# A change to a kernel

A Trainium2 kernel in raw Bass. Each change is traced through the code before it is run; then its result is given, and at the end why.

## The inputs

From the reference program:

~~~python
D_MODEL = 1024
BATCH = 1
SEQ = 256
DEPTH = 2
DEC_BATCH = 8
DEC_SEQ = 8
PAST_LEN = 2048
PAGE_SIZE = 128
HEAD_DIM = 64
ROT_DIM = HEAD_DIM // 4
ROPE_THETA = 500000.0
DIL_PAIRS = ((128, 1), (512, 4), (2048, 16))
N_GROUPS_A = 3
HEADS_PER_GROUP_A = 4
A_OUT = HEADS_PER_GROUP_A * HEAD_DIM
N_HEADS_B = 8
N_KV_B = 2
GQA_B = N_HEADS_B // N_KV_B
WINDOW_B = 128
B_Q = N_HEADS_B * HEAD_DIM
B_KV = N_KV_B * HEAD_DIM
IN_COLS = N_GROUPS_A * 3 * A_OUT + B_Q + 2 * B_KV + 2 * D_MODEL
D_FF = ((8 * D_MODEL // 3 + 127) // 128) * 128
BLK = 128
NORM_EPS = 1e-6
NEG = -1e30
SCALE = HEAD_DIM ** -0.5
kernel_name = "hybrid_dilated_sinkgqa_macaron_decode_step"
_drawn_inputs = setup_inputs
def setup_inputs(seed: int = 0) -> dict:
    key = jax.random.key(seed)
    ks = iter(jax.random.split(key, 24))
    f32 = jnp.float32
    def nrm(shape, scale):
        return jax.random.normal(next(ks), shape, f32) * scale
    def gain(shape):
        return 1.0 + 0.05 * jax.random.normal(next(ks), shape, f32)
    inp = {}
    inp["x_prompt"] = nrm((BATCH, SEQ, D_MODEL), 1.0)
    inp["x_sample"] = nrm((DEC_BATCH, DEC_SEQ, D_MODEL), 1.0)
    inp["cache_a1"] = nrm((DEPTH, DEC_BATCH, min(DIL_PAIRS[0][0], PAST_LEN), 2, HEADS_PER_GROUP_A, HEAD_DIM), 1.0)
    inp["cache_a2"] = nrm((DEPTH, DEC_BATCH, min(DIL_PAIRS[1][0], PAST_LEN), 2, HEADS_PER_GROUP_A, HEAD_DIM), 1.0)
    inp["cache_a3"] = nrm((DEPTH, DEC_BATCH, min(DIL_PAIRS[2][0], PAST_LEN), 2, HEADS_PER_GROUP_A, HEAD_DIM), 1.0)
    inp["cache_b"] = nrm((DEPTH, DEC_BATCH, min(WINDOW_B, PAST_LEN), 2, N_KV_B, HEAD_DIM), 1.0)
    inp["norm_ffn1"] = gain((DEPTH, D_MODEL))
    inp["ffn1_gate"] = nrm((DEPTH, D_MODEL, D_FF), D_MODEL ** -0.5)
    inp["ffn1_up"] = nrm((DEPTH, D_MODEL, D_FF), D_MODEL ** -0.5)
    inp["ffn1_down"] = nrm((DEPTH, D_FF, D_MODEL), D_FF ** -0.5)
    inp["norm_mix"] = gain((DEPTH, D_MODEL))
    inp["w_in"] = nrm((DEPTH, D_MODEL, IN_COLS), D_MODEL ** -0.5)
    inp["sinks"] = nrm((DEPTH, N_HEADS_B), 0.5)
    inp["w_branch_a"] = nrm((DEPTH, A_OUT, D_MODEL), A_OUT ** -0.5)
    inp["w_branch_b"] = nrm((DEPTH, B_Q, D_MODEL), B_Q ** -0.5)
    inp["w_out"] = nrm((DEPTH, D_MODEL, D_MODEL), D_MODEL ** -0.5)
    inp["norm_ffn2"] = gain((DEPTH, D_MODEL))
    inp["ffn2_gate"] = nrm((DEPTH, D_MODEL, D_FF), D_MODEL ** -0.5)
    inp["ffn2_up"] = nrm((DEPTH, D_MODEL, D_FF), D_MODEL ** -0.5)
    inp["ffn2_down"] = nrm((DEPTH, D_FF, D_MODEL), D_FF ** -0.5)
    inp["norm_final"] = gain((D_MODEL,))
    return inp
def setup_inputs(seed=0):
    import zlib
    import numpy as np
    out = dict(_drawn_inputs(seed))
    spreads = {}
    factors = {'sinks': 8.0}
    for name, (base, spread) in spreads.items():
        noise = np.random.default_rng([zlib.crc32(name.encode()), seed]).standard_normal(out[name].shape)
        drawn = base * np.exp(spread * noise) if base else spread * noise
        out[name] = __import__('jax').numpy.asarray(drawn.astype(out[name].dtype))
    for name, factor in factors.items():
        out[name] = (out[name] * factor).astype(out[name].dtype)
    return out
~~~

## The kernel

This version passes the check below. Parts that the changes do not touch are left out, as marked.

~~~python
from contextlib import ExitStack
import numpy as np
import concourse.bass as bass
from concourse import mybir
F32 = mybir.dt.float32
F32R = mybir.dt.float32r
ALU = mybir.AluOpType
ACT = mybir.ActivationFunctionType
P = 128
DEPTH = 2
D = 1024
SEQ = 256
NB, NT = 8, 8
TOK = SEQ + NB * NT
HD = 64
KD = D // P
F = ((8 * D // 3 + 127) // 128) * 128
KF = F // P
DILS = ((128, 1), (512, 4), (2048, 16))
NG = len(DILS)
SCALE = HD ** -0.5
EPS = 1e-6
NEG = -1e30
HALF = 32
CT = 13
WIN = 128
UT = 8
RAW = 4
RING = 4
DN_TILES = (6, 5, 6, 5)
DN_K0 = (0, 6, 11, 17)
BR_TILES = 6
W_OUT_AHEAD = 6
N_IN = 40
U_GU = (0, 132)
U_DN = (44, 176)
U_IN, U_BR, U_WO = 76, 116, 124
NU = 208
LOADS = (("x", 0), ("a", 0), ("x", 1), ("a", 1), ("x", 2), ("b", 0), ("x", 3), ("b", 1), ("w", 2), ("w", 3))
XPARTS = 4
LOAD_AFTER = {("b", 0): 0, ("b", 1): 1, ("w", 2): 2}
YPARTS = ((0, 3), (3, 5), (5, 7), (7, 8))
HALF_UNIT = UT // 2 * P
START_RUNS = ((0, (0, 1)), (0, (2, 3)), (1, (0, 1, 2, 3)), (0, (4, 5)), (1, (4, 5)), (0, (6, 7)), (1, (6, 7)))
WARM = 20
TILE_C = 80
R_GU, R_DN = (0, 68), (44, 112)
R_BR, R_WO = 52, 60
NR = 120
COLS = [("q", _g, _c) for _c in range(2) for _g in range(NG)]
# ... lines 51 to 55 left out
KV_UNITS = [u for u, c in enumerate(COLS) if c[0] in "kv"]
K_UNITS = [u for u in KV_UNITS if COLS[u][0] == "k"]
QK_UNITS = [u for u, c in enumerate(COLS) if c[0] in "qk"]
G_UNITS = [u for u, c in enumerate(COLS) if c[0] in ("ga", "gb")]
def qk_slot(kind, g, c):
    if g == 3:
        return 0 if kind == "k" else 1 + c
    return (5 if kind == "q" else 11) + 2 * g + c
def v_slot(g, c):
    return 6 if g == 3 else 2 * g + c
ITEMS = [("A", 0, 0), ("A", 0, 1), ("A", 1, 0), ("A", 1, 1), ("SA", 0, 0), ("SA", 1, 0)]
ITEMS += [("B", _c, _t) for _c in range(2) for _t in range(2)] + [("SB", 0, 0)]
NI = len(ITEMS)
SA0 = ITEMS.index(("SA", 0, 0))
SINKED = [i for i, _i in enumerate(ITEMS) if _i[0] in ("B", "SB")]
KV_RING = 5
KST = 3
T1 = 3
QK_GATES, QK_GATE0 = 12, 5
ROWS_LATER = 3
N_KV = 4 * CT
K_FULL = (0, CT, CT + 1)
N_QM = CT + 2
BLOCKS = (((0, 0), (0, 1), (1, 0), (2, 0)), ((1, 1), (2, 1), (0, 0), (0, 1)))
NBK = 4
def tokens(parity):
    return slice(parity, SEQ, 2)
BEATS = {10: "S0", 12: "T0 S1", 15: "T1 O0 S2", 18: "T2 O1 S3", 21: "T3 O2 S4", 24: "T4 O3 S5",
         26: "T5 O4 S6", 28: "T6 O5 S7", 30: "T7 O6 S8", 32: "T8 O7 S9", 34: "T9 O8 S10", 36: "T10 O9", 38: "O10"}
TILES = {10: 4, 12: 4, 15: 5, 18: 5, 21: 4, 23: 4, 26: 4, 28: 4, 30: 5, 32: 4, 34: 4, 36: 5}
FILL_Q = 6
# ... lines 87 to 110 left out
        for _ in range(TILES.get(u, 0)):
# ... lines 112 to 125 left out
INNER_ROWS = {}
STEPS = mixer_steps()
OUT_ORDER = [n for _k, n in STEPS if _k == "W"]
S_EVENTS = [n for _k, n in STEPS if _k == "S" and ITEMS[n][0] != "SA"]
T_EVENTS = [n for _k, n in STEPS if _k == "T"]
assert len(OUT_ORDER) == NI and len([_k for _k, _n in STEPS if _k in "KV"]) == N_KV
def before(kind, step):
    return sum(k == kind for k, _ in STEPS[:STEPS.index(step)])
def cache_load_places():
    at, last = {}, 0
    for kind, n in STEPS:
        if kind == "U":
            last = n
        if kind in ("K", "V"):
            at[n] = last
    return [8 + n for n in range(KV_RING)] + [min(at[n - KV_RING] + 7, 55) for n in range(KV_RING, N_KV)]
KV_PLACE = cache_load_places()
C_COS, C_SIN = 0, TOK
C_MA = 2 * TOK
C_MB = C_MA + NG * SEQ
C_SA = C_MB + SEQ
N_SA = NG * (P + HALF)
C_SB = C_SA + N_SA
N_SB = P + HALF
C_ID = C_SB + N_SB
N_C = C_ID + P
def constants():
# ... lines 153 to 156 left out
    pos = np.concatenate([np.arange(SEQ), np.tile(2048 + np.arange(NT), NB)]).astype(np.float32)
# ... lines 158 to 184 left out
BK_KV = 2
BK_ROWS = 6
BK_S = 3
BK_T = 5
BK_O = 7
BK_DN = 4
BK_WO = 5
BK_BR = ((3, 4), (0, 1))
def build(nc, a):
    ctx = ExitStack()
    with ctx:
        def sb(name, shape, dt=F32, where=ctx):
            return where.enter_context(nc.sbuf_tensor(name, shape, dt))
        def sem(name):
            return ctx.enter_context(nc.semaphore(name))
        const = sb("const", [P, N_C])
        ones = sb("ones", [P, P])
# ... lines 202 to 210 left out
        rms = sb("rms", [P, TOK])
        rinv = sb("rinv", [P, TOK])
        raw = sb("raw", [P, RAW, UT * P])
        whi = sb("whi", [P, RING, UT * P], F32R)
        wlo = sb("wlo", [P, RING, UT * P], F32R)
# ... lines 216 to 252 left out
            mhi = sb("mhi", [P, KD, TOK], F32R, out_mem)
            mlo = sb("mlo", [P, KD, TOK], F32R, out_mem)
            ma = sb("ma", [P, 2, TOK], F32, out_mem)
            mb = sb("mb", [P, 2, TOK], F32, out_mem)
        qm = qm_mem[:, 0:4 * N_QM * 6 * NT].rearrange("p (b j n) -> p b j n", b=4, j=N_QM)
        sh = sq[:, 0, :]
        sq0, xg = wide, wide
        pm = qm_mem[:, :].rearrange("p (f b i n) -> p f b i n", f=2, b=4, i=CT)
        ps = ctx.enter_context(nc.psum_tensor("ps", [P, 8, 512], F32))
# ... lines 262 to 269 left out
        spread = sem("spread")
# ... lines 271 to 273 left out
        whi_done = sem("whi_done")
        wlo_done = sem("wlo_done")
        unit_used = sem("unit_used")
        taken = sem("taken")
# ... lines 278 to 281 left out
        xhi_done = sem("xhi_done")
# ... lines 283 to 318 left out
        s_pts = sem("s_pts")
        s_new = sem("s_new")
        s_pv = sem("s_pv")
        s_ohi = sem("s_ohi")
        s_olo = sem("s_olo")
        mab_done = sem("mab_done")
        mhi_done = sem("mhi_done")
        mlo_done = sem("mlo_done")
        y_done = sem("y_done")
        copy_out = sem("copy_out")
        y_out = sem("y_out")
        block = ctx.enter_context(nc.Block())
        ident = const[:, C_ID:C_ID + P]
        def at(v):
            return bass.ds(v, 1)
        def plain(eng):
            eng.sem_inc(passed, 1)
        def gate(k):
            return qk[:, QK_GATE0 + k, :] if k < QK_GATES else gate_mem[:, k - QK_GATES, :]
        def segments(i):
            kind, _, t = ITEMS[i]
            return {"B": (P * (t + 1), 4), "A": (NBK * P, 2), "SB": (N_SB, 4), "SA": (N_SA, 1)}[kind]
        def segment(i, s):
            w = segments(i)[0]
            return e[:, s * w:(s + 1) * w]
        def out_place(i, o):
            kind, c, t = ITEMS[i]
            if kind == "B":
                return (o[:, 2 + 2 * c:4 + 2 * c, t * P:(t + 1) * P],
                        ps[:, BK_O, 0:2 * P].rearrange("p (c n) -> p c n", c=2))
            if kind == "A":
                return o[:, c, tokens(t)], ps[:, BK_O, 0:P]
            return (o[:, 2:6, SEQ:TOK].rearrange("p c (b n) -> p b c n", b=NB),
                    ps[:, BK_O, 0:2 * P].rearrange("p (b c n) -> p b c n", b=NB, c=4))
        def out_halves(half, hh, o):
            r = slice(HD * hh, HD * (hh + 1))
            s0 = SEQ + HALF * half
            src = ps[r, BK_O, 0:2 * (P + 2 * NT)].rearrange("p (c n) -> p c n", c=2)[:, :, 0:P]
            src = src.rearrange("p c (b x) -> p c b x", b=4)[:, :, :, NT * hh:NT * (hh + 1)]
            return o[r, 0:2, s0:s0 + HALF].rearrange("p c (b n) -> p c b n", b=4), src
        def skips_first_rows(u):
            kind, g, _ = COLS[u]
            return kind == "k" and g in (0, 3)
        def new_rows(g, c):
            return vnew[HALF * g:HALF * (g + 1), :, c * P:(c + 1) * P] if g < NG else vnb[:, :, :]
        def new_place(first, count):
            return BK_T + 1, slice(first * P, (first + count) * P)
        def score_wait(eng, L, i):
            eng.wait_ge(s_scores, L * len(S_EVENTS) + S_EVENTS.index(i) + 1)
        def transposed(i):
            return T_EVENTS.index(i) + 1
        def wait_item_out(eng, L, i):
            eng.wait_ge(s_pv, L * NI + OUT_ORDER.index(i) + 1)
        def k_stores(s):
            return len(K_UNITS[s::KST])
        def kvc_wait(eng, L, n):
            s = n % KV_RING
            per_layer = (N_KV - s + KV_RING - 1) // KV_RING
            eng.wait_ge(kvc_in[s], (L * per_layer + n // KV_RING + 1) * 16)
        def strided(ap, offset, dims):
            return bass.AP(tensor=ap.tensor, offset=ap.offset + offset, ap=[list(ap.ap[0])] + [list(d) for d in dims])
        @block.sync
        def _(sp):
# ... lines 382 to 390 left out
            def load_at(L, base, i, step, s, src, tiles):
                sp.wait_ge(wlo_done, L * NU + i * step + base + s + 1)
                sp.dma_start(raw[:, (base + s) % RAW, 0:tiles * P], src).then_inc(raw_in[(base + s) % RAW], 16)
            def one(ap):
                return ap.rearrange("o p n -> (o p) n")
            def ffn_loads(L, f):
                wg, wu, wd = (a[f"ffn{f + 1}_{k}"] for k in ("gate", "up", "down"))
                def group(i, copy):
                    for s in range(4):
                        w = (wg, wu)[s % 2]
                        load_at(L, U_GU[f], i, 4, s, one(w[at(L * KF + 2 * i + s // 2), :, :]), UT)
                        if copy is not None:
                            rows = slice(s * P // 4, (s + 1) * P // 4)
                            sp.dma_start(one(big_o[at(L), at(copy), f, rows, :].rearrange("l b k n -> (l b) k n")),
                                         one(big[at(L), at(copy), f, rows, :].rearrange("l b k n -> (l b) k n")))\
                                .then_inc(copy_out, 16)
# ... lines 407 to 494 left out
            def vpre_b(L):
                return a["vcache_b"][at(L), :, :, :].rearrange("l p b f -> (l p) b f")
            for part, n in LOADS:
# ... lines 498 to 502 left out
                else:
                    w = (a["ffn1_gate"], a["ffn1_up"])[n % 2]
                    cols = {"a": slice(0, HALF_UNIT), "b": slice(HALF_UNIT, UT * P), "w": slice(0, UT * P)}[part]
                    sp.dma_start(raw[:, n, cols], w[n // 2, :, cols]).then_inc(half_in[n] if part == "a" else raw_in[n], 16)
            for L in range(DEPTH):
                ffn_loads(L, 0)
# ... lines 509 to 511 left out
                mixer_loads(L)
                ffn_loads(L, 1)
            for part in YPARTS:
                m = slice(*part)
                sp.wait_ge(y_done, m.stop)
                sp.dma_start(a["y"][:, m, :], x[:, m, :]).then_inc(y_out, 16)
            sp.wait_ge(y_out, 16 * len(YPARTS))
            sp.wait_ge(copy_out, 16 * DEPTH * (4 * 2 * NB + 2 * KD + 4 * 2))
            sp.wait_ge(v_out, DEPTH * 7 * 48)
            for n in range(KST):
                sp.wait_ge(kst_out[n], DEPTH * k_stores(n) * 32)
        @block.tensor
        def _(pe):
            def product(out, slot, tile, hi, lo, first, last):
                w0, w1 = (w[:, slot, tile * P:(tile + 1) * P] for w in (whi, wlo))
                pe.matmul(out, w0, hi, start=first, stop=False)
                pe.matmul(out, w0, lo, start=False, stop=False)
                return pe.matmul(out, w1, hi, start=False, stop=last)
            def sum_squares(n):
                pe.wait_ge(ssq_done, (n + 1) * (KD + 1))
                pe.matmul(ps[:, BK_O, 0:TOK], ones[:, :], ssq[:, :], start=True, stop=True).then_inc(ms_ready, 1)
            def first_units(L, base, norm, bank):
                outs = []
                for s in range(2):
                    pe.wait_ge(wlo_done, L * NU + base + s + RAW + 1)
                    outs.append(bank(s))
                    for k in range(KD - 1):
# ... lines 539 to 562 left out
                def gate_up(i, units):
                    for s in units:
                        pe.wait_ge(wlo_done, L * NU + i * 4 + U_GU[f] + s + RAW + 1)
                        pe.wait_ge(taken, L * NR + i * 4 + R_GU[f] + s + 1)
                        for k in range(KD):
                            mm = product(ps[:, s, 0:TOK], s, k, xhi[:, k, :], xlo[:, k, :], k == 0, k == KD - 1)
                        mm.then_inc(unit_used, 1)
                def unit_by_halves(s):
                    for k in range(KD):
                        if k == 0:
                            pe.wait_ge(half_lo, s + 1)
                        elif k == KD // 2:
                            pe.wait_ge(wlo_done, RAW + s + 1)
                        mm = product(ps[:, s, 0:TOK], s, k, xhi[:, k, :], xlo[:, k, :], k == 0, k == KD - 1)
                    mm.then_inc(unit_used, 1)
                def first_gate_up(s):
                    pe.wait_ge(taken, L * NR + R_GU[f] + s + 1)
                    return ps[:, s, 0:TOK]
                def down(i, first):
                    for o in range(2):
                        pe.wait_ge(taken, L * NR + i * 2 + R_DN[f] + o + RING - 1)
                        for s in range(4):
                            pe.wait_ge(wlo_done, L * NU + i * 8 + U_DN[f] + 4 * o + s + RAW + 1)
                            for n in range(DN_TILES[s]):
                                k = DN_K0[s] + n
                                if first and o == 0:
                                    pe.wait_ge(actlo_done, L * 2 * KF + f * KF + 2 + k + 1)
                                mm = product(ps[:, BK_DN + o, 0:TOK], s, n, act_hi[:, k, :], act_lo[:, k, :],
                                             k == 0, k == KF - 1)
                            mm.then_inc(unit_used, 1)
# ... lines 593 to 606 left out
            def mixer_products(L):
# ... lines 608 to 729 left out
                    def q(b, j, c):
                        return qm[:, b, j, 2 * NT * c:2 * NT * c + HALF]
# ... lines 732 to 755 left out
                def cached_values(n):
                    half, i = divmod(n - 2 * CT, CT)
                    kvc_wait(pe, L, n)
                    if half == 1 and i == 0:
                        pe.wait_ge(osb_done, L * 2 + 1)
                    for b in range(4):
                        mm = pe.matmul(ps[HALF * b:HALF * (b + 1), BK_KV, 2 * P * half:2 * P * (half + 1)],
                                       pm[:, half, b, i, :],
                                       kvc[:, n % KV_RING, 2 * P * b:2 * P * (b + 1)],
                                       start=False, stop=i == CT - 1, skip_group_check=True)
                    mm.then_inc(kvc_used, 1)
                def output_rows(i):
                    pe.wait_ge(osb_done, L * 2 + ITEMS[i][1] + 1)
                    pe.wait_ge(s_olo, L * NI + OUT_ORDER.index(i))
                    for c in range(2):
                        mm = pe.transpose(ps[:, BK_O, c * P:(c + 1) * P], osb[:, c * P:(c + 1) * P], ident)
                    mm.then_inc(s_pv, 1)
# ... lines 773 to 794 left out
                for kind, n in STEPS:
                    if kind == "U" and n == 0:
                        first_units(L, U_IN, L * 3 + 1, lambda s: ps[:, s, 0:TOK])
                    elif kind == "U" and n > 1:
                        pe.wait_ge(wlo_done, L * NU + U_IN + n + RAW + 1)
                        pe.wait_ge(zs_done, L * N_IN + n - 1)
                        for k in range(KD):
# ... lines 802 to 817 left out
                for m in range(KD):
                    ba, bb = BK_BR[m % 2]
                    pe.wait_ge(wlo_done, L * NU + U_BR + m + RAW + 1)
                    if m == 0:
                        pe.wait_ge(s_olo, L * NI + NI)
                        pe.wait_ge(s_masked, L * NI + NI)
                    else:
                        if m == 1:
                            pe.wait_ge(zs_done, L * N_IN + N_IN)
                        pe.wait_ge(taken, L * NR + R_BR + m + RING - 1)
                    for k in range(BR_TILES):
                        out = ps[:, ba if k < 2 else bb, 0:TOK]
                        mm = product(out, m % RING, k, ohi[:, k, :], olo[:, k, :], k in (0, 2), k in (1, 5))
                    mm.then_inc(unit_used, 1)
                def w_out(m, ks):
                    for k in ks:
                        mm = product(ps[:, BK_WO + m % 2, 0:TOK], m % RING, k, mhi[:, k, :], mlo[:, k, :],
                                     k == 0, k == KD - 1)
                    return mm
                for m in range(KD):
                    if m != 1:
                        pe.wait_ge(wlo_done, L * NU + U_WO + m + RAW + 1)
                    if m >= 2:
                        pe.wait_ge(taken, L * NR + R_WO + m + RING - 1)
                        w_out(m, range(KD)).then_inc(unit_used, 1)
                    if m == 0:
                        for o in range(2):
                            pe.wait_ge(wlo_done, L * NU + U_WO + o + RAW + 1)
                            for k in range(W_OUT_AHEAD):
                                pe.wait_ge(mlo_done, L * KD + k + 1)
                                w_out(o, (k,))
                        for k in range(W_OUT_AHEAD, KD):
                            pe.wait_ge(mlo_done, L * KD + k + 1)
                            for o in range(2):
                                mm = w_out(o, (k,))
                                if k == KD - 1:
                                    mm.then_inc(unit_used, 1)
            pe.wait_ge(set_up, 2)
            for _ in range(WARM):
# ... lines 857 to 860 left out
                ffn_products(L, 1)
            last = 3 * DEPTH
            pe.wait_ge(ssq_done, last * (KD + 1) + KD)
            for c in range(TOK // TILE_C):
                pe.matmul(ps[0:TILE_C, BK_O, c:c + 1], ssq[:, c * TILE_C:(c + 1) * TILE_C], ones[:, 0:1],
                          start=c == 0, stop=False, skip_group_check=True)
            pe.wait_ge(sq_done, (last + 1) * KD)
            for c in range(TOK // TILE_C):
                mm = pe.matmul(ps[0:TILE_C, BK_O, c:c + 1], sq[:, (KD - 1) % 2, c * TILE_C:(c + 1) * TILE_C],
                               ones[:, 0:1], start=False, stop=c == TOK // TILE_C - 1, skip_group_check=True)
            mm.then_inc(ms_ready, 1)
            pe.wait_ge(diag_done, 1)
            pe.matmul(ps[:, BK_S, 0:TOK], ones[0:TILE_C, :], diag[0:TILE_C, :], start=True, stop=True).then_inc(spread, 1)
        @block.scalar
        def _(act):
            def round_unit(L, base, i, step, s, tiles):
                act.wait_ge(unit_used, L * NU + i * step + base + s + 1)
                act.wait_ge(raw_in[(base + s) % RAW], (L * (NU // RAW) + i * (step // RAW) + (base + s) // RAW + 1) * 16)
                nc.scalar.activation(whi[:, (base + s) % RING, 0:tiles * P], raw[:, (base + s) % RAW, 0:tiles * P],
                                     ACT.Copy).then_inc(whi_done, 1)
            def root(n):
                act.wait_ge(ms_ready, n + 1)
                nc.scalar.activation(rms[:, :], ps[:, BK_O, 0:TOK], ACT.Sqrt, bias=eps[:, :], scale=1.0 / D)\
                    .then_inc(rms_done, 1)
            def chunk(t, m):
                return t[:, m, :] if isinstance(m, int) else t[:, at(m), :].rearrange("p o n -> p (o n)")
            def gain(norm, m):
                if isinstance(norm, int) and isinstance(m, int):
                    return gains[:, norm, m:m + 1]
                g = gains[:, :, :].rearrange("p n k -> p (n k)")
                return g[:, at(norm * KD + m)]
            def round_x(norm, m, slot):
                nc.scalar.activation(chunk(xhi, m), chunk(x, m), ACT.Copy, scale=gain(norm, m)).then_inc(xhi_done, 1)
                act.wait_ge(ssq_done, norm * (KD + 1) + m)
                plain(act)
                nc.scalar.activation(sq[:, slot, :], chunk(x, m), ACT.Square).then_inc(sq_done, 1)
            def last_x(m, slot):
                norm = 3 * DEPTH
                act.wait_ge(ssq_done, norm * (KD + 1) + m)
                plain(act)
                nc.scalar.activation(sq[:, slot, :], chunk(x, m), ACT.Square).then_inc(sq_done, 1)
                nc.scalar.activation(chunk(xg, m), chunk(x, m), ACT.Copy, scale=gain(norm, m)).then_inc(xhi_done, 1)
            def ffn_act(L, f):
                def gate_up(i, first, tiles):
                    early = first and L == 0 and f == 0
                    if early:
                        round_unit(L, U_GU[f] + 4, i, 4, 0, tiles[0])
                    if first:
                        root(L * 3 + 2 * f)
                    for s in range(4):
                        if s % 2 == 0:
                            act.wait_ge(taken, L * NR + i * 4 + R_GU[f] + s + RING + 1)
                            nc.scalar.activation(gate_s[:, s // 2, :], gate_s[:, s // 2, :], ACT.Silu)\
                                .then_inc(silu_done, 1)
                        if not (early and s == 0):
                            round_unit(L, U_GU[f] + 4, i, 4, s, tiles[s])
                        if s % 2 == 1:
                            act.wait_ge(prod_done, L * 2 * KF + i * 2 + f * KF + s // 2 + 1)
                            j = i * 2 + s // 2
                            dst = act_hi[:, j, :] if isinstance(j, int) else \
                                act_hi[:, at(j), :].rearrange("p o n -> p (o n)")
                            nc.scalar.activation(dst, up_s[:, s // 2, :], ACT.Copy).then_inc(acthi_done, 1)
                def down(i, tail):
                    for o in range(2):
                        for s in range(4):
                            if not (o == 1 and tail == "end"):
                                round_unit(L, U_DN[f] + 4, i, 8, 4 * o + s,
                                           UT if o == 1 and tail == "next" else DN_TILES[s])
                        if o == 1 and tail == "end":
                            nc.scalar.activation(rms[:, 0:1], eps[:, :], ACT.Sqrt)
                        act.wait_ge(taken, L * NR + i * 2 + R_DN[f] + o + RING + 1)
                        if L == DEPTH - 1 and f == 1:
                            last_x(i * 2 + o, o)
                        else:
                            round_x(L * 3 + 1 + 2 * f, i * 2 + o, o)
# ... lines 936 to 942 left out
            def mixer_act(L):
                act.wait_ge(const_in, 32)
                for kind, n in STEPS:
# ... lines 946 to 1022 left out
                    elif kind == "E":
                        act.wait_ge(kvc_used, L * N_KV + CT)
                        nc.scalar.activation(sts[:, :], ps[:, BK_KV, 0:N_SA], ACT.Copy).then_inc(sts_done, 1)
                    elif kind == "Y":
                        act.wait_ge(kvc_used, L * N_KV + (3 + ITEMS[n][1]) * CT)
                        if ITEMS[n][1] == 1:
                            act.wait_ge(s_pv, L * NI + OUT_ORDER.index(SA0) + 1)
                        f0 = 2 * P * ITEMS[n][1]
                        nc.scalar.activation(osb[:, :], ps[:, BK_KV, f0:f0 + 2 * P], ACT.Copy).then_inc(osb_done, 1)
                    elif kind == "W":
                        act.wait_ge(s_pv, L * NI + OUT_ORDER.index(n) + 1)
# ... lines 1034 to 1037 left out
                        else:
                            to, src = out_place(n, ohi)
                            mm = nc.scalar.activation(to, src, ACT.Copy)
                        mm.then_inc(s_ohi, 1)
                for m in range(KD):
                    round_unit(L, U_BR + 4, 0, 0, m, BR_TILES if m < 4 else UT)
                    act.wait_ge(mab_done, L * KD + m + 1)
                    nc.scalar.activation(mhi[:, m, :], ma[:, m % 2, :], ACT.Copy).then_inc(mhi_done, 1)
                for m in range(KD):
                    round_unit(L, U_WO + 4, 0, 0, m, UT)
                    act.wait_ge(taken, L * NR + R_WO + m + RING + 1)
                    round_x(L * 3 + 2, m, m % 2)
            def start_half(s, b):
                cols = slice(b * HALF_UNIT, (b + 1) * HALF_UNIT)
                act.wait_ge(half_in[s] if s < 2 and b == 0 else raw_in[s], 16)
                nc.scalar.activation(whi[:, s, cols], raw[:, s, cols], ACT.Copy).then_inc(whi_done if b else half_hi, 1)
            act.dma_start(gains[:, :, :], a["gains"]).then_inc(gains_in, 16)
            act.wait_ge(set_up, 2)
            nc.scalar.activation(rms[:, 0:1], eps[:, :], ACT.Copy)
            act.wait_ge(gains_in, 16)
            for part in range(XPARTS):
                act.wait_ge(x_in[part], 16)
                for m in (2 * part, 2 * part + 1):
                    nc.scalar.activation(xhi[:, m, :], x[:, m, :], ACT.Copy, scale=gain(0, m)).then_inc(xhi_done, 1)
                start_half(part % 2, part // 2)
            start_half(2, 0)
# ... lines 1064 to 1070 left out
                ffn_act(L, 0)
                mixer_act(L)
                ffn_act(L, 1)
            act.wait_ge(ms_ready, 3 * DEPTH + 1)
            nc.scalar.activation(root_c[0:TILE_C, :], ps[0:TILE_C, BK_O, 0:TOK // TILE_C], ACT.Sqrt,
                                 bias=eps[0:TILE_C, :], scale=1.0 / D).then_inc(rms_done, 1)
        @block.vector
        def _(dve):
            def rest_unit(L, base, i, step, s, tiles):
                dve.wait_ge(whi_done, L * NU + i * step + base + s + 1)
                nc.vector.tensor_tensor(wlo[:, (base + s) % RING, 0:tiles * P], raw[:, (base + s) % RAW, 0:tiles * P],
                                        whi[:, (base + s) % RING, 0:tiles * P].bitcast(F32), ALU.subtract)\
                    .then_inc(wlo_done, 1)
            def chunk(t, m):
                return t[:, m, :] if isinstance(m, int) else t[:, at(m), :].rearrange("p o n -> p (o n)")
            def gain(norm, m):
                if isinstance(norm, int) and isinstance(m, int):
                    return gains[:, norm, m:m + 1]
                g = gains[:, :, :].rearrange("p n k -> p (n k)")
                return g[:, at(norm * KD + m)]
            def rest_x(norm, m):
                dve.wait_ge(xhi_done, norm * KD + m + 1)
                nc.vector.scalar_tensor_tensor(chunk(xlo, m), chunk(x, m), gain(norm, m), chunk(xhi, m).bitcast(F32),
                                               ALU.mult, ALU.subtract).then_inc(xs_ready, 1)
            def invert(n):
                dve.wait_ge(rms_done, n + 1)
                nc.vector.reciprocal(rinv[:, :], rms[:, :]).then_inc(rinv_ready, 1)
                dve.wait_ge(rinv_ready, n + 1)
            def add_to_x(L, bank, m, result, factor):
                nc.vector.scalar_tensor_tensor(chunk(x, m), ps[:, bank, 0:TOK], factor, chunk(x, m),
                                               ALU.mult, ALU.add).then_inc(taken, 1)
                dve.wait_ge(taken, L * NR + result + RING + 1)
            def ffn_vec(L, f):
                def gate_up(i, first, tiles):
                    early = first and L == 0 and f == 0
                    if early:
                        rest_unit(L, U_GU[f] + 4, i, 4, 0, tiles[0])
                    if first:
                        invert(L * 3 + 2 * f)
                    for s in range(4):
                        dve.wait_ge(unit_used, L * NU + i * 4 + U_GU[f] + s + RING + 1)
                        if s % 2 == 0:
                            dve.wait_ge(actlo_done, L * 2 * KF + i * 2 + f * KF + s // 2 + 1)
                        nc.vector.tensor_tensor((gate_s, up_s)[s % 2][:, s // 2, :], ps[:, s, 0:TOK], rinv[:, :],
                                                ALU.mult).then_inc(taken, 1)
                        if not (early and s == 0):
                            rest_unit(L, U_GU[f] + 4, i, 4, s, tiles[s])
                def down(i, tail):
                    norm = L * 3 + 1 + 2 * f
                    for o in range(2):
                        for s in range(4):
                            if s == 3:
                                dve.wait_ge(unit_used, L * NU + i * 8 + U_DN[f] + 4 * o + s + RING + 1)
                                add_to_x(L, BK_DN + o, i * 2 + o, i * 2 + R_DN[f] + o, 0.5)
                            if not (o == 1 and tail == "end"):
                                rest_unit(L, U_DN[f] + 4, i, 8, 4 * o + s,
                                          UT if o == 1 and tail == "next" else DN_TILES[s])
                        if norm < 3 * DEPTH:
                            rest_x(norm, i * 2 + o)
                gate_up(0, True, (UT,) * 4)
                with dve.Fori(1, KF // 2 - 1) as i:
                    gate_up(i, False, (UT,) * 4)
                gate_up(KF // 2 - 1, False, DN_TILES)
                with dve.Fori(0, KD // 2 - 1) as i:
                    down(i, "same")
                down(KD // 2 - 1, "end" if L == DEPTH - 1 and f == 1 else "next")
            def mixer_vec(L):
                dve.wait_ge(const_in, 32)
                def finish_gate(k):
                    dve.wait_ge(gtanh_done, L * 16 + k + 1)
                    nc.vector.tensor_scalar(gate(k), gate(k), 0.5, 0.5, ALU.mult, ALU.add)\
                        .then_inc(gate_ready, 1)
                shuffle = [p + 8 if p < 8 else p - 8 if p < 16 else p for p in range(32)]
                for kind, n in STEPS:
# ... lines 1145 to 1242 left out
                    elif kind == "N":
                        segs = segments(n)[1]
                        dve.wait_ge(s_exp, L * NI + n + 1)
                        if n in SINKED:
                            nc.vector.tensor_tensor(den[:, :], den[:, :], esk[:, :], ALU.add).then_inc(s_den, 1)
                            dve.wait_ge(s_den, L * len(SINKED) + SINKED.index(n) + 1)
                        nc.vector.reciprocal(rden[:, 0:segs], den[:, 0:segs]).then_inc(s_rden, 1)
                        dve.wait_ge(s_rden, L * NI + n + 1)
# ... lines 1251 to 1263 left out
                        mm.then_inc(s_olo, 1)
                for m in range(KD):
                    ba, bb = BK_BR[m % 2]
                    dve.wait_ge(unit_used, L * NU + U_BR + m + RING + 1)
                    dve.wait_ge(gate_ready, L * 16 + 2 * m + 2)
                    if m >= 2:
                        dve.wait_ge(mlo_done, L * KD + m - 1)
                    nc.vector.tensor_tensor(ma[:, m % 2, :], ps[:, ba, 0:TOK], gate(2 * m), ALU.mult)
                    nc.vector.tensor_tensor(mb[:, m % 2, :], ps[:, bb, 0:TOK], gate(2 * m + 1), ALU.mult)\
                        .then_inc(taken, 1)
                    rest_unit(L, U_BR + 4, 0, 0, m, BR_TILES if m < 4 else UT)
                for m in range(KD):
                    dve.wait_ge(unit_used, L * NU + U_WO + m + RING + 1)
                    add_to_x(L, BK_WO + m % 2, m, R_WO + m, 1.0)
                    rest_unit(L, U_WO + 4, 0, 0, m, UT)
                    rest_x(L * 3 + 2, m)
            dve.sem_inc(wlo_done, RAW)
            dve.sem_inc(unit_used, RING)
            dve.sem_inc(taken, RING)
            dve.sem_inc(actlo_done, 2)
            nc.vector.memset(ones[:, :], 1.0).then_inc(set_up, 1)
            nc.vector.memset(eps[:, :], EPS).then_inc(set_up, 1)
            def start_rest(s, b):
                cols = slice(b * HALF_UNIT, (b + 1) * HALF_UNIT)
                dve.wait_ge(whi_done if b else half_hi, s + 1)
                nc.vector.tensor_tensor(wlo[:, s, cols], raw[:, s, cols], whi[:, s, cols].bitcast(F32), ALU.subtract)\
                    .then_inc(wlo_done if b else half_lo, 1)
            dve.wait_ge(gains_in, 16)
            for part in range(XPARTS):
# ... lines 1293 to 1316 left out
            nc.vector.tensor_tensor(diag[0:TILE_C, :].rearrange("p (c n) -> p c n", c=n_c),
                                    strided(ident[0:TILE_C, 0:TILE_C], 0, ((0, n_c), (1, TILE_C))),
                                    strided(inv_c[0:TILE_C, :], 0, ((1, n_c), (0, TILE_C))), ALU.mult)\
                .then_inc(diag_done, 1)
            dve.wait_ge(spread, 1)
            dve.wait_ge(xhi_done, (3 * DEPTH + 1) * KD)
            for m0, m1 in YPARTS:
                m = slice(m0, m1)
                nc.vector.tensor_tensor(x[:, m, :], xg[:, m, :], strided(ps[:, BK_S, 0:TOK], 0, ((0, m1 - m0), (1, TOK))),
                                        ALU.mult).then_inc(y_done, m1 - m0)
        @block.gpsimd
        def _(pool):
            def chunk(t, m):
                return t[:, m, :] if isinstance(m, int) else t[:, at(m), :].rearrange("p o n -> p (o n)")
            def clear_squares(norm):
                pool.wait_ge(rinv_ready, norm)
                plain(pool)
                nc.gpsimd.memset(ssq[:, :], 0.0).then_inc(ssq_done, 1)
            def add_squares(norm, m, slot):
                pool.wait_ge(ssq_done, norm * (KD + 1) + m + 1)
                pool.wait_ge(sq_done, norm * KD + m + 1)
                nc.gpsimd.tensor_tensor(ssq[:, :], ssq[:, :], sq[:, slot, :], ALU.add).then_inc(ssq_done, 1)
            def ffn_pool(L, f):
                with pool.Fori(0, KF // 2) as i:
                    for q in range(2):
                        pool.wait_ge(silu_done, L * 2 * KF + i * 2 + f * KF + q + 1)
                        pool.wait_ge(taken, L * NR + i * 4 + R_GU[f] + 2 * q + 2 + RING)
                        nc.gpsimd.tensor_tensor(up_s[:, q, :], gate_s[:, q, :], up_s[:, q, :], ALU.mult)\
                            .then_inc(prod_done, 1)
                        pool.wait_ge(acthi_done, L * 2 * KF + i * 2 + f * KF + q + 1)
                        j = i * 2 + q
                        nc.gpsimd.tensor_tensor(chunk(act_lo, j), up_s[:, q, :], chunk(act_hi, j).bitcast(F32),
                                                ALU.subtract).then_inc(actlo_done, 1)
                norm = L * 3 + 1 + 2 * f
                clear_squares(norm)
                for i in range(KD // 2):
                    for o in range(2):
                        if not (norm == 3 * DEPTH and i == KD // 2 - 1 and o == 1):
                            add_squares(norm, i * 2 + o, o)
            def mixer_pool(L):
                pool.wait_ge(unit_used, L * NU + RING + U_IN)
                plain(pool)
                nc.gpsimd.memset(qm[:, :, :, :], 0.0).then_inc(qm_zero, 1)
                pool.wait_ge(tabs_ready, L * 2 + 2)
                for kind, n in STEPS:
                    if kind == "K" and n == 2 * CT - 1:
                        pool.wait_ge(kvc_used, L * N_KV + 2 * CT)
                        plain(pool)
                        nc.gpsimd.memset(qm_mem[:, :], 0.0).then_inc(pm_zero, 1)
                    if kind != "U":
                        continue
                    what, g, c = COLS[n]
                    pool.wait_ge(zs_done, L * N_IN + n + 1)
                    if n >= T1:
                        used_by = n - T1
                        if used_by in QK_UNITS:
                            pool.wait_ge(rope_done, L * 17 + QK_UNITS.index(used_by) + 1)
                        elif used_by in KV_UNITS:
                            pool.wait_ge(kvt_done, L * 14 + KV_UNITS.index(used_by) + 1)
                        else:
                            pool.wait_ge(gtanh_done, L * 16 + G_UNITS.index(used_by) + 1)
                    by = cosr if what in "qk" else rinv
                    nc.gpsimd.tensor_tensor(t1[:, n % T1, :], zs[:, n % 2, :], by[:, :], ALU.mult).then_inc(t1_done, 1)
                norm = L * 3 + 2
                for m in range(KD):
                    pool.wait_ge(taken, L * NR + R_BR + m + RING + 1)
                    nc.gpsimd.tensor_tensor(ma[:, m % 2, :], ma[:, m % 2, :], mb[:, m % 2, :], ALU.add)\
                        .then_inc(mab_done, 1)
                    pool.wait_ge(mhi_done, L * KD + m + 1)
                    nc.gpsimd.tensor_tensor(mlo[:, m, :], ma[:, m % 2, :], mhi[:, m, :].bitcast(F32), ALU.subtract)\
                        .then_inc(mlo_done, 1)
                clear_squares(norm)
                for m in range(KD):
                    add_squares(norm, m, m % 2)
            for L in range(DEPTH):
                ffn_pool(L, 0)
                mixer_pool(L)
                ffn_pool(L, 1)
def tiles_of(w, order=None):
    l, k, n = w.shape
    w = w.reshape(l, k // P, P, n // P, P).transpose(0, 3, 2, 1, 4).reshape(l, n // P, P, k)
    return np.ascontiguousarray(w if order is None else w[:, order]).reshape(-1, P, k)
def gqa_columns(w, axis):
    shape = list(w.shape)
    split = shape[:axis] + [2, 4, HD] + shape[axis + 1:]
    return w.reshape(split).swapaxes(axis, axis + 1).reshape(shape)
def lay_out(inputs):
# ... lines 1404 to 1409 left out
    rows = np.tile(np.repeat(s.reshape(DEPTH, 2, 4), NT, axis=2), 4)
# ... lines 1411 to 1429 left out
    tiles = [i["cache_a1"]] + [i["cache_a2"][:, :, r::4] for r in range(4)] + [i["cache_a3"][:, :, r::16] for r in range(8)]
# ... lines 1431 to 1440 left out
_OUTS = {"y": (P, KD, TOK)}
# ... lines 1442 to 1444 left out
def kernel(**inputs):
# ... lines 1446 to 1449 left out
    aps = {n: nc.dram_tensor(f"in_{n}", v.shape, mybir.dt.from_np(v.dtype), kind="ExternalInput").ap() for n, v in arrays.items()}
    for n, shape in _OUTS.items():
        aps[n] = nc.dram_tensor(f"out_{n}", shape, F32, kind="ExternalOutput").ap()
# ... lines 1453 to 1458 left out
~~~

## The check

Each version is built for the chip and then run in the instruction-level simulator with its race detector on. The run must end, and the outputs must be finite and agree with the reference within bounds. A version can fail by a data race, a semaphore race, a deadlock, NaN or inf, wrong values, a read of memory that it has not written, or a refusal by the build. The simulator fills memory that was never written with NaN and refuses most reads of bytes that still belong to an earlier tile. The race detector takes semaphore waits and drains, with what follows from them, as order. Queue order serves between TensorE's matmuls and transposes, except in the row-tile case below; on another engine it does not order a compute instruction's write after an earlier compute instruction's read, whatever the distance. It also counts as data races, when nothing orders them, two engines on one PSUM bank and 32-partition quadrant, reads included; two matmuls from different row tiles of one tiling mode into one bank and quadrant; and two Pool instructions in which different Q7 cores both read or both write the same 16 partitions, the cores being counted from each operand's start partition. A wait on an engine's compute instruction covers its earlier compute instructions. Most reads of SBUF or PSUM bytes last written under another tensor's name are refused, padding included.

## Change 1, to the kernel above

~~~diff
--- before.py
+++ after.py
@@ -39,7 +39,9 @@
 LOADS = (("x", 0), ("a", 0), ("x", 1), ("a", 1), ("x", 2), ("b", 0), ("x", 3), ("b", 1), ("w", 2), ("w", 3))
 XPARTS = 4
 LOAD_AFTER = {("b", 0): 0, ("b", 1): 1, ("w", 2): 2}
-YPARTS = ((0, 3), (3, 5), (5, 7), (7, 8))
+YPARTS = ((0, 3), (3, 5), (5, 6))
+YPOOL = (6, 7)
+WARM_END = (3, 6)
 HALF_UNIT = UT // 2 * P
 START_RUNS = ((0, (0, 1)), (0, (2, 3)), (1, (0, 1, 2, 3)), (0, (4, 5)), (1, (4, 5)), (0, (6, 7)), (1, (6, 7)))
 WARM = 20
@@ -188,7 +190,7 @@
 BK_T = 5
 BK_O = 7
 BK_DN = 4
-BK_WO = 5
+BK_WO = (5, 6, 2)
 BK_BR = ((3, 4), (0, 1))
 def build(nc, a):
     ctx = ExitStack()
@@ -322,6 +324,11 @@
         s_ohi = sem("s_ohi")
         s_olo = sem("s_olo")
         mab_done = sem("mab_done")
+        last_mab = sem("last_mab")
+        last_mlo = sem("last_mlo")
+        lo4_done = sem("lo4_done")
+        y_pool = sem("y_pool")
+        spread_sb = sem("spread_sb")
         mhi_done = sem("mhi_done")
         mlo_done = sem("mlo_done")
         y_done = sem("y_done")
@@ -515,7 +522,10 @@
                 m = slice(*part)
                 sp.wait_ge(y_done, m.stop)
                 sp.dma_start(a["y"][:, m, :], x[:, m, :]).then_inc(y_out, 16)
-            sp.wait_ge(y_out, 16 * len(YPARTS))
+            for n, m in enumerate(YPOOL):
+                sp.wait_ge(y_pool, n + 1)
+                sp.dma_start(a["y"][:, m, :], x[:, m, :]).then_inc(y_out, 16)
+            sp.wait_ge(y_out, 16 * (len(YPARTS) + len(YPOOL)))
             sp.wait_ge(copy_out, 16 * DEPTH * (4 * 2 * NB + 2 * KD + 4 * 2))
             sp.wait_ge(v_out, DEPTH * 7 * 48)
             for n in range(KST):
@@ -831,23 +841,27 @@
                     mm.then_inc(unit_used, 1)
                 def w_out(m, ks):
                     for k in ks:
-                        mm = product(ps[:, BK_WO + m % 2, 0:TOK], m % RING, k, mhi[:, k, :], mlo[:, k, :],
+                        mm = product(ps[:, BK_WO[m % 3], 0:TOK], m % RING, k, mhi[:, k, :], mlo[:, k, :],
                                      k == 0, k == KD - 1)
                     return mm
                 for m in range(KD):
                     if m != 1:
                         pe.wait_ge(wlo_done, L * NU + U_WO + m + RAW + 1)
                     if m >= 2:
-                        pe.wait_ge(taken, L * NR + R_WO + m + RING - 1)
+                        if m >= 3:
+                            pe.wait_ge(taken, L * NR + R_WO + m + RING - 2)
                         w_out(m, range(KD)).then_inc(unit_used, 1)
                     if m == 0:
                         for o in range(2):
                             pe.wait_ge(wlo_done, L * NU + U_WO + o + RAW + 1)
                             for k in range(W_OUT_AHEAD):
-                                pe.wait_ge(mlo_done, L * KD + k + 1)
+                                pe.wait_ge(mlo_done, L * (KD - 1) + k + 1)
                                 w_out(o, (k,))
                         for k in range(W_OUT_AHEAD, KD):
-                            pe.wait_ge(mlo_done, L * KD + k + 1)
+                            if k < KD - 1:
+                                pe.wait_ge(mlo_done, L * (KD - 1) + k + 1)
+                            else:
+                                pe.wait_ge(last_mlo, L + 1)
                             for o in range(2):
                                 mm = w_out(o, (k,))
                                 if k == KD - 1:
@@ -864,11 +878,15 @@
             for c in range(TOK // TILE_C):
                 pe.matmul(ps[0:TILE_C, BK_O, c:c + 1], ssq[:, c * TILE_C:(c + 1) * TILE_C], ones[:, 0:1],
                           start=c == 0, stop=False, skip_group_check=True)
+            for _ in range(WARM_END[0]):
+                pe.matmul(ps[:, 0, 0:P], ones[:, :], ones[:, :], start=True, stop=True)
             pe.wait_ge(sq_done, (last + 1) * KD)
             for c in range(TOK // TILE_C):
                 mm = pe.matmul(ps[0:TILE_C, BK_O, c:c + 1], sq[:, (KD - 1) % 2, c * TILE_C:(c + 1) * TILE_C],
                                ones[:, 0:1], start=False, stop=c == TOK // TILE_C - 1, skip_group_check=True)
             mm.then_inc(ms_ready, 1)
+            for _ in range(WARM_END[1]):
+                pe.matmul(ps[:, 0, 0:P], ones[:, :], ones[:, :], start=True, stop=True)
             pe.wait_ge(diag_done, 1)
             pe.matmul(ps[:, BK_S, 0:TOK], ones[0:TILE_C, :], diag[0:TILE_C, :], start=True, stop=True).then_inc(spread, 1)
         @block.scalar
@@ -1041,7 +1059,10 @@
                         mm.then_inc(s_ohi, 1)
                 for m in range(KD):
                     round_unit(L, U_BR + 4, 0, 0, m, BR_TILES if m < 4 else UT)
-                    act.wait_ge(mab_done, L * KD + m + 1)
+                    if m < KD - 1:
+                        act.wait_ge(mab_done, L * (KD - 1) + m + 1)
+                    else:
+                        act.wait_ge(last_mab, L + 1)
                     nc.scalar.activation(mhi[:, m, :], ma[:, m % 2, :], ACT.Copy).then_inc(mhi_done, 1)
                 for m in range(KD):
                     round_unit(L, U_WO + 4, 0, 0, m, UT)
@@ -1074,6 +1095,8 @@
             act.wait_ge(ms_ready, 3 * DEPTH + 1)
             nc.scalar.activation(root_c[0:TILE_C, :], ps[0:TILE_C, BK_O, 0:TOK // TILE_C], ACT.Sqrt,
                                  bias=eps[0:TILE_C, :], scale=1.0 / D).then_inc(rms_done, 1)
+            act.wait_ge(spread, 1)
+            nc.scalar.activation(rms[:, :], ps[:, BK_S, 0:TOK], ACT.Copy).then_inc(spread_sb, 1)
         @block.vector
         def _(dve):
             def rest_unit(L, base, i, step, s, tiles):
@@ -1103,8 +1126,6 @@
             def ffn_vec(L, f):
                 def gate_up(i, first, tiles):
                     early = first and L == 0 and f == 0
-                    if early:
-                        rest_unit(L, U_GU[f] + 4, i, 4, 0, tiles[0])
                     if first:
                         invert(L * 3 + 2 * f)
                     for s in range(4):
@@ -1113,7 +1134,10 @@
                             dve.wait_ge(actlo_done, L * 2 * KF + i * 2 + f * KF + s // 2 + 1)
                         nc.vector.tensor_tensor((gate_s, up_s)[s % 2][:, s // 2, :], ps[:, s, 0:TOK], rinv[:, :],
                                                 ALU.mult).then_inc(taken, 1)
-                        if not (early and s == 0):
+                        if early and s == 0:
+                            dve.wait_ge(lo4_done, 1)
+                            dve.sem_inc(wlo_done, 1)
+                        else:
                             rest_unit(L, U_GU[f] + 4, i, 4, s, tiles[s])
                 def down(i, tail):
                     norm = L * 3 + 1 + 2 * f
@@ -1267,14 +1291,21 @@
                     dve.wait_ge(unit_used, L * NU + U_BR + m + RING + 1)
                     dve.wait_ge(gate_ready, L * 16 + 2 * m + 2)
                     if m >= 2:
-                        dve.wait_ge(mlo_done, L * KD + m - 1)
+                        dve.wait_ge(mlo_done, L * (KD - 1) + m - 1)
                     nc.vector.tensor_tensor(ma[:, m % 2, :], ps[:, ba, 0:TOK], gate(2 * m), ALU.mult)
                     nc.vector.tensor_tensor(mb[:, m % 2, :], ps[:, bb, 0:TOK], gate(2 * m + 1), ALU.mult)\
                         .then_inc(taken, 1)
+                    if m == KD - 1:
+                        dve.wait_ge(taken, L * NR + R_BR + m + RING + 1)
+                        nc.vector.tensor_tensor(ma[:, m % 2, :], ma[:, m % 2, :], mb[:, m % 2, :], ALU.add)\
+                            .then_inc(last_mab, 1)
+                        dve.wait_ge(mhi_done, (L + 1) * KD)
+                        nc.vector.tensor_tensor(mlo[:, m, :], ma[:, m % 2, :], mhi[:, m, :].bitcast(F32), ALU.subtract)\
+                            .then_inc(last_mlo, 1)
                     rest_unit(L, U_BR + 4, 0, 0, m, BR_TILES if m < 4 else UT)
                 for m in range(KD):
                     dve.wait_ge(unit_used, L * NU + U_WO + m + RING + 1)
-                    add_to_x(L, BK_WO + m % 2, m, R_WO + m, 1.0)
+                    add_to_x(L, BK_WO[m % 3], m, R_WO + m, 1.0)
                     rest_unit(L, U_WO + 4, 0, 0, m, UT)
                     rest_x(L * 3 + 2, m)
             dve.sem_inc(wlo_done, RAW)
@@ -1378,7 +1409,7 @@
                     by = cosr if what in "qk" else rinv
                     nc.gpsimd.tensor_tensor(t1[:, n % T1, :], zs[:, n % 2, :], by[:, :], ALU.mult).then_inc(t1_done, 1)
                 norm = L * 3 + 2
-                for m in range(KD):
+                for m in range(KD - 1):
                     pool.wait_ge(taken, L * NR + R_BR + m + RING + 1)
                     nc.gpsimd.tensor_tensor(ma[:, m % 2, :], ma[:, m % 2, :], mb[:, m % 2, :], ALU.add)\
                         .then_inc(mab_done, 1)
@@ -1388,10 +1419,17 @@
                 clear_squares(norm)
                 for m in range(KD):
                     add_squares(norm, m, m % 2)
+            pool.wait_ge(whi_done, RAW + 1)
+            nc.gpsimd.tensor_tensor(wlo[:, 0, :], raw[:, 0, :], whi[:, 0, :].bitcast(F32), ALU.subtract)\
+                .then_inc(lo4_done, 1)
             for L in range(DEPTH):
                 ffn_pool(L, 0)
                 mixer_pool(L)
                 ffn_pool(L, 1)
+            pool.wait_ge(spread_sb, 1)
+            pool.wait_ge(xhi_done, (3 * DEPTH + 1) * KD)
+            for m in YPOOL:
+                nc.gpsimd.tensor_tensor(x[:, m, :], xg[:, m, :], rms[:, :], ALU.mult).then_inc(y_pool, 1)
 def tiles_of(w, order=None):
     l, k, n = w.shape
     w = w.reshape(l, k // P, P, n // P, P).transpose(0, 3, 2, 1, 4).reshape(l, n // P, P, k)
~~~

### Trace

1. Hunks in order.
 - Constants: `YPARTS` stops at chunk 6, and `YPOOL = (6, 7)` and `WARM_END = (3, 6)` are new. `BK_WO` becomes banks 5, 6, 2.
 - Semaphores: `last_mab`, `last_mlo`, `lo4_done`, `y_pool`, `spread_sb`.
 - SP: two more stores of `x`, and a new `y_out` total.
 - PE: `w_out` over three banks, `mlo_done` counted by 7 per layer, `last_mlo` for k=7, idle matmuls into bank 0 at the end.
 - ACT: `mab_done` counted by 7, `last_mab`, and at the end a copy of bank `BK_S` into `rms`.
 - DVE: the rest of unit 4 is replaced by a wait and `sem_inc(wlo_done, 1)`; the last branch sum and `mlo[:, 7, :]` are made here.
 - Pool: the loop runs over 7 chunks, unit 4's rest is computed at the start, and two chunks of `y` at the end.

2. Three banks for `w_out`. Chunks m=0,3,6 use bank 5, m=1,4,7 bank 6, m=2,5 bank 2. At m=3 the wait is `taken >= L*NR + 60 + 3 + 4 - 2`; with the initial RING of 4 that is 61 results, so m=0's add has read bank 5. At m=7 it is 65 results, so m=4 is taken and bank 6 is free. m=2 has no such wait: is bank 2 still being read? Its printed mixer readers are the ACT copies "E" and "Y". `output_rows` makes PE wait for `osb_done` up to `L * 2 + ITEMS[i][1] + 1`, which covers the second "Y" and the earlier ACT reads. Some other mixer lines are left out.

3. What follows on bank 2. FFN 2 unit s=2 waits `taken >= L*NR + 68 + 2 + 1`, that is 67 results. The m=5 add is result 66, so bank 2 has been read before it is overwritten.

4. Counts by 7. Pool now increments `mab_done` and `mlo_done` for m=0..6. DVE at m=7 waits `mlo_done >= L*7 + 6`, which is Pool's m=5, the last user of slot 1 in `ma` and `mb`. PE waits `L*7 + k + 1` for k up to 6 and then `last_mlo >= L + 1`. ACT does the same with `mab_done` and `last_mab`. For L=1, k=0 the value is 8, one beyond layer 0's total of 7. The printed waits agree.

5. Could the last chunk hang? DVE at m=7 raises `taken`, waits for it (covering the `ma` write before it), adds, and raises `last_mab`. It then waits `mhi_done >= (L+1)*8`. ACT needs `round_unit` of unit `U_BR+4+7 = 131` first. That needs `unit_used` after branch m=7, already given, and the load of unit 131, which waits for the rest of unit 127, done by DVE at m=3. ACT then passes `last_mab`, copies, and DVE continues. There is no cycle.

6. The new DVE subtract writes `mlo[:, 7, :]`; PE reads it after `last_mlo`. In layer 1 the overwrite comes after the `unit_used` of layer 0's `w_out`. Both SBUF inputs start at partition 0, so the different-quadrant hang of the Trainium skill's VectorE page does not arise.

7. Unit 4 at the start. Pool waits `whi_done >= 5`: four start units, then ACT's early `round_unit`, which itself waited `unit_used >= 5`, so PE has finished reading `wlo` slot 0. Pool covers all 1024 columns, equal to UT tiles. DVE waits `lo4_done` and then runs `sem_inc(wlo_done, 1)`, taking it from 8 to 9.

8. Can that sequencer increment overtake the four start rests on `wlo_done`? Before it comes `invert(0)`, whose reciprocal is followed by `dve.wait_ge(rinv_ready, n + 1)`. A wait on a compute instruction covers the engine's earlier compute instructions, so the start increments that precede `invert` have landed; lines 1293 to 1316, holding some of them, are left out. The s=1 rest follows the increment. PE's unit 4 and SP's reload of raw slot 0 both wait for 9, hence for Pool's write and read.

9. Idle matmuls at the end write `ps[:, 0, 0:P]`. Bank 0's last reader is DVE's gate product in the last FFN, taken before the downs. The open accumulation is in bank 7, and `start=True` clears bits only in bank 0. That holds.

10. The end. PE writes `ps[:, BK_S, 0:TOK]`, bank 3, and raises `spread`. The new ACT lines are `act.wait_ge(spread, 1)` and `nc.scalar.activation(rms[:, :], ps[:, BK_S, 0:TOK], ACT.Copy).then_inc(spread_sb, 1)`. DVE, unchanged, has `dve.wait_ge(spread, 1)`, `dve.wait_ge(xhi_done, (3 * DEPTH + 1) * KD)`, and then `tensor_tensor` with `strided(ps[:, BK_S, 0:TOK], ...)` for parts (0,3), (3,5), (5,6). Does anything order ACT's read of bank 3 against DVE's three?

11. DVE to ACT: the `xhi_done` total is reached by ACT's last `last_x`, before `ms_ready` and the root, so it lies before ACT's copy and does not cover it. `spread_sb` is waited for only by Pool. ACT to DVE: ACT waits only for `spread`, and `y_done` is waited for by SP alone. Both engines start from the same semaphore, on all 128 partitions, so in every quadrant of bank 3. The Trainium skill's PSUM page says that ScalarE and VectorE on one bank and quadrant at once collide, reads against reads included. The check counts this as a data race.

12. Remaining places. Pool's `x[:, 6..7, :]` follows `spread_sb` and `xhi_done`, `xg` is complete by then, and Pool reads `rms`, not PSUM. The `rms` overwrite comes after DVE's reciprocals, through PE's final chain. `y_done` reaches 3, 5, 6, matching `m.stop`; `y_pool` reaches 1, 2; `y_out` expects 16 × 5, and five stores are issued.

13. Weighing: the banks, counts and start-up handoff close on printed lines. The unordered ACT and DVE reads of bank 3 follow from printed lines and hold on every schedule. Nothing earlier was found to stop the run, so the forecast is a data race reported on PSUM bank 3 at the end.

Verdict before the run: it fails with a data race (chance of passing: 4 in 100).

### Result

The version failed with a data race.

~~~text
PsumBankConflict: PSUM bank conflict (core 0): DVE READ(ps) and the earlier Activation READ(ps) both use PSUM bank 3, partitions 0-31, and nothing orders them: the earlier instruction is Activation instruction #1035 and engine DVE is only synchronized with Activation instructions through #1034.
Prior Instruction I-10505 : ACT Activation wait:S[spread]>=1 out=[dt.float32@rms_set:[[320, 128], [1, 320]]] in=[dt.float32@ps_set+1536:[[4096, 128], [1, 320]], 0, 1, 0] func=ActivationFunctionType.Copy  update:S[spread_sb]++1
Current Instruction I-12558 : DVE TensorTensor out=[dt.float32@x_set:[[2560, 128], [1, 960]]] in=[dt.float32@wide_set:[[2560, 128], [1, 960]], dt.float32@ps_set+1536:[[4096, 128], [0, 3], [1, 320]]] op=AluOpType.mult  update:S[y_done]+=3
~~~

## Trying a fix

Steps 10 and 11 found it: Activation #1035, waiting `S[spread]>=1`, and the DVE `TensorTensor` with `S[y_done]+=3` both read bank 3; DVE is synchronized only through #1034. DVE must also wait for `spread_sb`; holding ACT back behind `y_done` would delay Pool's share.

~~~diff
--- before.py
+++ after.py
@@ -1351,4 +1351,5 @@
                 .then_inc(diag_done, 1)
             dve.wait_ge(spread, 1)
+            dve.wait_ge(spread_sb, 1)
             dve.wait_ge(xhi_done, (3 * DEPTH + 1) * KD)
             for m0, m1 in YPARTS:
~~~

ACT raises `spread_sb` when its copy of bank 3 completes, so all three DVE reads now follow it; Pool touches no PSUM. The copy needs only `spread` and earlier ACT work, none of which waits for `y_done`, so no cycle arises. No count changes. The remaining risk is a fault between Pool's last two products and left-out lines, or a semaphore report that the first stop hid; both look small. Chance of passing: 93 in 100.

The patched version passed the check.

The run confirms the repair: with the wait on `spread_sb`, the patched version passed in the simulator, though it was not run on a chip. It cures the fault, because DVE reads bank 3 only after ACT's copy completes. It gives up any overlap of that copy with DVE's first part of `y`. The kept `dve.wait_ge(spread, 1)` is redundant, as `spread_sb` already follows `spread`. Pool's two chunks and the other hunks stay as the change made them; none was tested alone.

## Why change 1 failed

In the kernel before change 1, DVE alone read the bank after `spread`. A chip would be harmed where the reads overlap: that page reports status 1004 and mostly wrong read data. Not run on a chip.

The trace in hindsight. Steps 10 and 11 decided it.

Step 5 has two false numbers. "unit `U_BR+4+7 = 131`" should be 116 + 4 + 7 = 127. "the rest of unit 127, done by DVE at m=3" should be unit 123, since 116 + 4 + 3 = 123, the earlier user of raw slot 3. Its finding of no cycle stands: ACT's wait of 128 on `unit_used`, less the initial 4, means 124 units used, through branch m=7.

Step 2 on bank 2 and step 8 on the start increments rested partly on left-out lines. The patched version keeps the three banks, the counts by 7 and Pool's unit 4, and it passed, so those doubts are settled as far as the simulator goes.

To carry over. When a change gives a second engine a read of a PSUM bank, check that a wait orders it against every other engine's access to that bank and quadrant, reads included. Two engines released by the same semaphore are not ordered with each other by that wait alone.
